# A change to a kernel

A Trainium2 kernel in raw Bass. Each change is traced through the code before it is run; then its result is given, and at the end why.

## The inputs

From the reference program:

~~~python
D_MODEL = 1024
BATCH = 1
SEQ = 256
DEPTH = 1
D_FF = 2816
F_GROUPS = 4
F_GROUP_CH = 128
F_WIDTH = F_GROUPS * F_GROUP_CH
DA_HEADS = 4
DA_HEAD_DIM = 64
DA_V_DIM = 2 * DA_HEAD_DIM
QK_WIDTH = DA_HEADS * 2 * DA_HEAD_DIM
V_WIDTH = DA_HEADS * DA_V_DIM
GATE_WIDTH = 2 * D_MODEL
IN_WIDTH = F_WIDTH + 2 * QK_WIDTH + V_WIDTH + GATE_WIDTH
REL_BUCKETS = 32
REL_MAX_DIST = 128
Q_BLOCK = 128
NORM_EPS = 1e-6
SUBLN_EPS = 1e-5
DEPTH_2 = 2
CHUNK = 64
N_A_LAYERS = DEPTH_2 // 2
N_B_LAYERS = DEPTH_2 - N_A_LAYERS
A_WIDTH = 2 * D_MODEL
A_GROUP_LEN = 128
A_HEAD_CH = 128
A_HEADS = A_WIDTH // A_HEAD_CH
B_HEAD_DIM = 64
B_HEADS = D_MODEL // B_HEAD_DIM
B_WIDTH = B_HEADS * B_HEAD_DIM
B_PREV_CHUNKS = 8
B_BAND = (B_PREV_CHUNKS + 1) * CHUNK
B_LEFT_PAD = B_PREV_CHUNKS * CHUNK
REL_CLIP = 256
N_REL = 2 * REL_CLIP + 1
EPS = 1e-6
NEG_INF = -1e30
_drawn_inputs = setup_inputs
def setup_inputs(seed=0):
    out = dict(first_inputs(seed))
    for name, value in second_inputs(seed + 1).items():
        if name != "x":
            out[name + "_2"] = value
    return out
def setup_inputs(seed=0):
    import zlib
    import numpy as np
    out = dict(_drawn_inputs(seed))
    spreads = {}
    factors = {'ffn1_norm': 4.879,
     'mix_norm': 2.947,
     'lambda_k1': 8.0,
     'lambda_q2': 8.0,
     'subln_g': 7.006,
     'ffn2_norm': 6.946,
     'a_norm_g_2': 3.753,
     'a_ln_g_2': 8.0,
     'a_ln_b_2': 8.0,
     'kv_norm_g_2': 8.0,
     'b_norm_g_2': 8.0,
     'final_norm_g_2': 2.843}
    for name, (base, spread) in spreads.items():
        noise = np.random.default_rng([zlib.crc32(name.encode()), seed]).standard_normal(out[name].shape)
        drawn = base * np.exp(spread * noise) if base else spread * noise
        out[name] = __import__('jax').numpy.asarray(drawn.astype(out[name].dtype))
    for name, factor in factors.items():
        out[name] = (out[name] * factor).astype(out[name].dtype)
    return out
~~~

## The kernel

This version passes the check below. Parts that the changes do not touch are left out, as marked.

~~~python
from contextlib import ExitStack
import numpy as np
import concourse.bass as bass
from concourse import mybir
from concourse.alu_op_type import AluOpType as ALU
P = 128
TOK = 256
NT = TOK // P
D = 1024
KD = D // P
BC = 256
FF = 2816
NF = FF // BC
HEADS1, VDIM1, DH = 4, 128, 64
HEADS2 = 16
AW = 2048
CHUNK = 64
NREL2 = 513
LAMBDA_INIT = 0.2
NEG = -1e30
N_FROM = [1, 2, 3, 4, 5, 6, 7, 8, 12, 16, 23, 32, 46, 64, 91]
BUCKETS = list(range(15, -1, -1)) + list(range(17, 32))
STEPS = [1 - n for n in N_FROM[::-1]] + N_FROM
NSTEP = len(STEPS)
BLOCKS = []
# ... lines 26 to 42 left out
NTH = {b: n for n, b in enumerate(BLOCKS)}
NB = len(BLOCKS)
NRAW, NHL = 4, 4
LEAD = 3
# ... lines 47 to 52 left out
UNITS = [(0, 0), (0, 1), (1, 0), (1, 1), (2, 0), (2, 1), (3, 0), (4, 0), (3, 1), (4, 1),
         (5, 0), (5, 1), (6, 0), (6, 1), (7, 0), (7, 1)]
RS_COL = {("norm", g, t): (32 + 2 * g + t, 1) for g in (0, 1) for t in range(NT)}
# ... lines 56 to 59 left out
RS_ORDER = list(RS_COL)
GAINS = ["ffn1_norm", "mix_norm", "ffn2_norm", "final_norm", "a_norm_g_2", "kv_norm_g_2", "b_norm_g_2",
         "final_norm_g_2"]
def rows_done(g, t, half=1):
    return 2 * UNITS.index((g, t)) + half + 1
def squares_done(g, t):
    return 2 * [u for u in UNITS if u[0] != 6].index((g, t)) + 2
SEMS = {
# ... lines 68 to 76 left out
    "silu": "first gate (bank G) -> SA", "act_b": "second gate (bank U) -> SB", "h": "h in SBUF",
    "hh": "hi part of h", "hl": "lo part of h", "gated_f": "Fourier branch gated", "gated_o": "attention branch gated",
    "bias_pos": "positions, bucket table and steps loaded", "bias_rel": "steps of bias_prepare",
    "bias_dve": "VectorE's additions", "bias_mask": "VectorE's masks",
    "bias_tmp": "GpSimd's products", "bias_acc": "GpSimd's additions",
    "lam": "VectorE's steps of lambda", "lam_act": "exponentials of lambda",
    "m_q": "Q -> SBUF", "m_k": "K -> SBUF", "m_v": "V -> SBUF", "m_uf": "Fourier input -> SBUF",
    "m_s": "score banks", "m_add": "bias added", "m_max": "row maxima", "m_neg": "negated maxima",
# ... lines 85 to 101 left out
def build(nc, T, out):
    f32, f32r, i32, bf16 = mybir.dt.float32, mybir.dt.float32r, mybir.dt.int32, mybir.dt.bfloat16
    ACT, AX = mybir.ActivationFunctionType, mybir.AxisListType
    ctx = ExitStack()
    with ctx:
        KB = 1024
        cursor = [-(-nc.sbuf_base // 64) * 64]
        def at(name, cols, dt, offset):
            return nc.alloc_sbuf_tensor_at(name, [P, cols], dt, offset=offset)
        def region(size):
            cursor[0] += -(-size // 32) * 32
            assert cursor[0] <= nc.sbuf_usable_end
            return cursor[0] - -(-size // 32) * 32
        def sb(name, cols, dt=f32):
            return at(name, cols, dt, region(4 * cols))
        RAW = [sb(f"raw{s}", KD * BC) for s in range(NRAW)]
        HI = [sb(f"hi{s}", KD * BC, f32r) for s in range(NHL)]
        LO = [sb(f"lo{s}", KD * BC, f32r) for s in range(NHL)]
        X = sb("residual", NT * D)
        XN = sb("xn", NT * D)
        xn1 = cursor[0] - 4 * D
        HH_LAST, HL_LAST = at("h_hi_last", 512, f32r, xn1), at("h_lo_last", 512, f32r, xn1 + 2 * KB)
        XT = [sb("xT_hi", KD * TOK, f32r), sb("xT_lo", KD * TOK, f32r)]
        GAIN = [sb("gain0", D), sb("gain1", D)]
        SA, SB, H = sb("stage_a", 512), sb("stage_b", 512), sb("h", 512)
        HH, HL = sb("h_hi", 512, f32r), sb("h_lo", 512, f32r)
        IDENT = sb("ident", P)
        ZERO = at("zero", P, bf16, region(2 * P))
        ST = sb("stats", 112)
        HALF = sb("minus_half", 4)
        r0 = region(16 * KB)
        XK = [at("xTk_hi", KD * TOK, f32r, r0), at("xTk_lo", KD * TOK, f32r, r0 + 8 * KB)]
        FT = [at("fourierT_hi", 4 * TOK, f32r, r0), at("fourierT_lo", 4 * TOK, f32r, r0 + 4 * KB)]
        OT = [at("attnT_hi", 4 * TOK, f32r, r0 + 8 * KB), at("attnT_lo", 4 * TOK, f32r, r0 + 12 * KB)]
        VG = at("v_gelu", NT * AW, f32, r0)
        a0 = region(44 * KB)
        B1 = at("bias1", HEADS1 * NT * TOK, f32, a0)
        QT1, KT1 = at("qT1", 512, f32, a0 + 8 * KB), at("kT1", 512, f32, a0 + 10 * KB)
        V1 = [at("v1a", 512, f32, a0 + 12 * KB), at("v1b", 512, f32, a0 + 14 * KB)]
        UF = at("ufT", 512, f32, a0 + 16 * KB)
        CC = at("dft_ch", 256, f32, a0 + 18 * KB)
        CS = at("dft_tok", NT * 2 * TOK, f32, a0 + 19 * KB)
        PT1 = [at("attnT_a", 512, f32, a0 + 23 * KB), at("attnT_b", 512, f32, a0 + 25 * KB)]
        SUBG = at("subln", VDIM1, f32, a0 + 27 * KB)
        LQ = at("lambda_in", 4 * DH, f32, a0 + 27 * KB + 512)
        REL = at("rel", NT * TOK, f32, a0 + 29 * KB)
        BTMP = at("bias_step", 4 * 512, f32, a0 + 31 * KB)
        STAB = at("step_table", NSTEP * 5, f32, a0 + 39 * KB)
        RBI = at("rel_bias", 32 * HEADS1, f32, a0 + 39 * KB + 704)
        POS = at("positions", 3 * TOK + 8, i32, a0 + 40 * KB + 256)
        APAR = at("ln_slices", 3 * BC, f32, a0)
        WS = at("ws", 2 * P, f32, a0 + 3 * KB)
        WT = at("wsT", 2 * P, f32, a0 + 4 * KB)
        VN = at("v_norm", 512, f32, a0 + 5 * KB)
        VL = at("v_ln", 512, f32, a0 + 7 * KB)
        MX = at("mixed", 512, f32, a0 + 9 * KB)
        HB = at("bias2", HEADS2 * TOK, f32, a0)
        PTB = at("probsT1", 4 * 2 * P, f32, a0 + 16 * KB)
        G, U, M, R = [ctx.enter_context(nc.psum_tensor(n, [P, 512], f32)) for n in ("pG", "pU", "pM", "pR")]
        ACC = [ctx.enter_context(nc.psum_tensor(f"pAcc{i}", [P, 512], f32)) for i in range(4)]
        XBANK, XBANK_M = (G, U, M, R), (G, U, R, ACC[0])
        VSUM = ST[:, 96:112]
        S = {n: ctx.enter_context(nc.semaphore("s_" + n)) for n in SEMS}
        full = [ctx.enter_context(nc.semaphore(f"s_full{s}")) for s in range(NRAW)]
        def v3(ap, a):
            return ap.rearrange("p (a c) -> p a c", a=a)
        def fbc(ap, n):
            return ap.unsqueeze(2).broadcast_to([ap.shape[0], ap.shape[1], n])
        def cols_of(w, j):
            return w.rearrange("(k p) c -> p k c", p=P)[:, :, bass.ts(j, BC)]
        def rows_of(w, j):
            return w.rearrange("(n r p) c -> p n r c", r=2, p=P)[:, j, :, :]
        w_in, a_in, w_kv, w_qz = T["w_in"][0], T["a_w_in_2"][0], T["w_kv_2"], T["b_w_qz_2"][0]
        COLS = {("ffn1", "gate"): (T["ffn1_wg"][0], 0), ("ffn1", "up"): (T["ffn1_wu"][0], 0),
# ... lines 176 to 181 left out
        ROWS = {("ffn1", "down"): T["ffn1_wd"][0], ("gates", "wout"): T["w_out"][0], ("ffn2", "down"): T["ffn2_wd"][0],
# ... lines 183 to 198 left out
        def hi(act, n):
            if n < NB:
                act.wait_ge(full[n % NRAW], LANDED[n])
                if n >= NHL:
                    act.wait_ge(S["used"], n - NHL + 1)
                act.activation(HI[n % NHL][:, :], RAW[n % NRAW][:, :], ACT.Copy).then_inc(S["hi"], 1)
        def lo(dve, n):
            if n < NB:
                dve.wait_ge(S["hi"], n + 1)
                dve.tensor_tensor(LO[n % NHL][:, :], RAW[n % NRAW][:, :], HI[n % NHL][:, :].bitcast(f32),
                                  ALU.subtract).then_inc(S["lo"], 1)
        def load_gain(sp, n):
            w = T[GAINS[n]]
            w = w if len(w.shape) == 1 else w[0]
            if n > 1:
                sp.wait_ge(S["xn"], rows_done(n - 2, 1))
            sp.dma_start(GAIN[n % 2][:, :], w.partition_broadcast(P)).then_inc(S[f"gain{n % 2}"], 16)
# ... lines 216 to 228 left out
        def to_tokens(pe, n, bank, x, tiles=range(NT), half_way=0):
            wh, wl = v3(HI[n % NHL][:, :], KD), v3(LO[n % NHL][:, :], KD)
            for t in tiles:
                o = bank[:, t * BC:(t + 1) * BC]
                for k in range(KD):
                    if half_way and k == KD // 2:
                        pe.wait_ge(S["xt_lo"], half_way)
                    xh, xl = (v3(x[c][:, :], KD)[:, k, t * P:(t + 1) * P] for c in range(2))
                    pe.matmul(o, xh, wh[:, k, :], start=(k == 0), stop=False)
                    pe.matmul(o, xh, wl[:, k, :], start=False, stop=False)
                    end = pe.matmul(o, xl, wh[:, k, :], start=False, stop=(k == KD - 1))
            return end
        CONTRACT = {"ffn1": "down", "gates": "wout", "ffn2": "down", "gmlp": "aout", "chunk": "bout"}
        COUNT = {"ffn1": NF, "gates": 4, "ffn2": NF, "gmlp": 8, "chunk": 4}
        def h_parts(ph, i):
            return (HH_LAST, HL_LAST) if i == COUNT[ph] - 1 else (HH, HL)
        def contract(pe, ph, i, tiles=range(NT)):
# ... lines 246 to 263 left out
        def open_acc(pe):
            for b in ACC:
                pe.matmul(b[:, :], ZERO[:, :], ZERO[:, 0:1].broadcast_to([P, 512]), start=True, stop=False,
                          skip_group_check=True)
        def xt_bank(q, b):
            return (ACC if q == 5 else XBANK_M if q in (1, 4) else XBANK)[b]
        def transposes(pe, q, t):
            g = q if q < 3 else q + 1
            for half in range(2):
                b = 2 * t + half
                pe.wait_ge(S["xn"], rows_done(g, t, half))
                for k in range(4):
                    c = t * D + (4 * half + k) * P
                    end = pe.transpose(xt_bank(q, b)[:, k * P:(k + 1) * P], XN[:, c:c + P], IDENT[:, :])
                end.then_inc(S["xt_ps"], 1)
# ... lines 279 to 311 left out
        def m_dft1(pe, j):
            pe.wait_ge(S["m_uf"], j + 1)
            pe.wait_ge(S["const_in"], 16 * 7)
            pe.wait_ge(S["m_v"], j + 1)
            for t, bank in enumerate((M, R)):
                for g in range(2):
                    end = pe.matmul(bank[:, g * 256:(g + 1) * 256], UF[:, g * TOK + t * P:g * TOK + (t + 1) * P],
                                    CC[:, :], start=True, stop=True)
            end.then_inc(S["m_t1_ps"], 1)
        def m_dft2(pe, j):
            pe.wait_ge(S["m_t1a"], j + 1)
            pe.wait_ge(S["m_t1b"], j + 1)
            for g in range(2):
                for n in range(4):
                    t, c = n // 2, n % 2
                    end = pe.matmul(R[:, g * TOK:(g + 1) * TOK],
                                    (SA, SB)[t][:, g * 256 + c * P:g * 256 + (c + 1) * P],
                                    CS[:, (2 * t + c) * TOK:(2 * t + c + 1) * TOK], start=(n == 0), stop=(n == 3))
            end.then_inc(S["m_ft_ps"], 1)
        def m_pT(pe, j):
            for h in range(2):
                pe.wait_ge(S["m_attn"], 4 * j + 2 * h + 2)
                for qt in range(NT):
                    for kt in range(2):
                        end = pe.transpose(ACC[h][:, kt * TOK + qt * P:kt * TOK + (qt + 1) * P],
                                           XN[:, (2 * h + qt) * 512 + kt * P:(2 * h + qt) * 512 + (kt + 1) * P],
                                           IDENT[:, :])
                end.then_inc(S["m_pT_ps"], 1)
        PVB, OTB = (U, ACC[2]), (ACC[3], ACC[3])
        def m_pv(pe, j):
            pe.wait_ge(S["m_pT"], 2 * j + 2)
            pe.wait_ge(S["m_k"], 2)
            for qt in range(NT):
                for h in range(2):
                    for kt in range(2):
                        end = pe.matmul(PVB[j][:, (2 * qt + h) * P:(2 * qt + h + 1) * P],
                                        PT1[h][:, kt * TOK + qt * P:kt * TOK + (qt + 1) * P],
                                        V1[j][:, kt * BC + h * P:kt * BC + (h + 1) * P], start=(kt == 0), stop=(kt == 1))
            end.then_inc(S["m_pv"], 1)
        def m_oT(pe, j):
            pe.wait_ge(S["m_onn"], 4 * j + 4)
            if j:
                pe.wait_ge(S["m_oT_lo"], j)
            for qt in range(NT):
                for h in range(2):
                    end = pe.transpose(OTB[j][:, h * TOK + qt * P:h * TOK + (qt + 1) * P],
                                       H[:, (2 * qt + h) * P:(2 * qt + h + 1) * P], IDENT[:, :])
            end.then_inc(S["m_oT"], 1)
# ... lines 360 to 497 left out
        def b_pT(pe, i):
            pe.wait_ge(S["b_rcp"], i + 1)
            for bank, heads in ((G, (0, 1)), (U, (2, 3))):
                for c, h in enumerate(heads):
                    for kt in range(2):
                        end = pe.transpose(bank[:, (2 * c + kt) * P:(2 * c + kt + 1) * P],
                                           XN[:, h * TOK + kt * P:h * TOK + (kt + 1) * P], IDENT[:, :])
                end.then_inc(S["b_pT_ps"], 1)
            for h in range(4):
                end = pe.transpose(R[:, h * P:(h + 1) * P], XN[:, D + h * P:D + (h + 1) * P], IDENT[:, :])
            end.then_inc(S["b_pT_ps"], 1)
        def b_pv(pe, i):
            pe.wait_ge(S["b_pTa"], 2 * (i + 1))
            pe.wait_ge(S["b_pTb"], i + 1)
            for h in range(4):
                pe.matmul(R[:, h * DH:(h + 1) * DH], GAIN[0][:, 512 + h * P:512 + (h + 1) * P],
                          XN[:, 1536 + h * DH:1536 + (h + 1) * DH], start=True, stop=True)
                for kt in range(2):
                    end = pe.matmul(R[:, BC + h * DH:BC + (h + 1) * DH], PTB[:, (2 * h + kt) * P:(2 * h + kt + 1) * P],
                                    XN[:, 1536 + kt * BC + h * DH:1536 + kt * BC + (h + 1) * DH],
                                    start=(kt == 0), stop=(kt == 1))
            end.then_inc(S["b_pv"], 1)
        def b_ozT(pe, i):
            pe.wait_ge(S["b_ozz"], i + 1)
            for r in range(2):
                for qt in range(NT):
                    end = pe.transpose(R[:, r * TOK + qt * P:r * TOK + (qt + 1) * P],
                                       H[:, qt * BC + r * P:qt * BC + (r + 1) * P], IDENT[:, :])
            end.then_inc(S["b_ozT"], 1)
# ... lines 527 to 575 left out
        def half_row(t, c):
            return slice(t * D + c * 512, t * D + (c + 1) * 512)
        def square(act, g, t, c):
            act.activation(SA[:, :] if (t, c) == (1, 0) else XN[:, half_row(t, c)], X[:, half_row(t, c)], ACT.Square,
                           scale=D ** -0.5,
                           accum_out=ST[:, 4 * g + 2 * t + c:4 * g + 2 * t + c + 1]).then_inc(S["ssq"], 1)
        def variance(dve, g, t):
            dve.wait_ge(S["ssq"], squares_done(g, t))
            c = RS_COL["norm", g, t][0]
            k = 4 * g + 2 * t
            dve.tensor_scalar(ST[:, c:c + 1], ST[:, k:k + 1], ST[:, k + 1:k + 2], 1e-6, ALU.add,
                              ALU.add).then_inc(S["var"], 1)
        def power(pool, what):
            c, w = RS_COL[what]
            pool.wait_ge(S["var"], RS_ORDER.index(what) + 1)
            pool.tensor_tensor(ST[:, c:c + w], ST[:, c:c + w], HALF[:, 0:w], ALU.pow).then_inc(S["rsqrt"], 1)
        def rows(dve, g, t, dst, rstd_of=None):
            what = ("norm", g if rstd_of is None else rstd_of, t)
            c = RS_COL[what][0]
            dve.wait_ge(S["rsqrt"], RS_ORDER.index(what) + 1)
            dve.wait_ge(S[f"gain{g % 2}"], 16 * (g // 2 + 1))
            for n in range(2):
                dve.scalar_tensor_tensor(out=dst[:, half_row(t, n)], in0=X[:, half_row(t, n)], scalar=ST[:, c:c + 1],
                                         in1=GAIN[g % 2][:, n * 512:(n + 1) * 512], op0=ALU.mult,
                                         op1=ALU.mult).then_inc(S["xn"], 1)
        def add_acc(dve, t, c, scale):
            dve.scalar_tensor_tensor(out=X[:, half_row(t, c)], in0=ACC[2 * t + c][:, :], scalar=scale,
                                     in1=X[:, half_row(t, c)], op0=ALU.mult, op1=ALU.add).then_inc(S["res"], 1)
        def xt_dst(x, b):
            t, half = b // 2, b % 2
            return v3(x[:, :], KD)[:, 4 * half:4 * half + 4, t * P:(t + 1) * P]
        def xt_hi(act, q, x, b):
            act.wait_ge(S["xt_ps"], 4 * q + b + 1)
            act.activation(xt_dst(x[0], b), v3(xt_bank(q, b)[:, :], 4), ACT.Copy).then_inc(S["xt_hi"], 1)
        def xt_lo(dve, q, x, b):
            dve.wait_ge(S["xt_hi"], 4 * q + b + 1)
            dve.tensor_tensor(xt_dst(x[1], b), v3(xt_bank(q, b)[:, :], 4), xt_dst(x[0], b).bitcast(f32),
                              ALU.subtract).then_inc(S["xt_lo"], 1)
        def h_hi(act, ph, i):
            if 0 < i < COUNT[ph] - 1:
                act.wait_ge(S["used"], NTH[ph, CONTRACT[ph], i - 1] + 1)
            act.wait_ge(S["h"], H0[ph] + i + 1)
            act.activation(h_parts(ph, i)[0][:, :], H[:, :], ACT.Copy).then_inc(S["hh"], 1)
        def act_norm(act, r, g, q=None, x=None):
            for t, c in ((0, 0), (0, 1), (1, 0), (1, 1)):
                if q is not None and (t, c) == (1, 0):
                    xt_hi(act, q, x, 0)
                act.wait_ge(S["res"], 4 * r + 2 * t + c + 1)
                square(act, g, t, c)
            if q is not None:
                for b in range(1, 4):
                    xt_hi(act, q, x, b)
        def act_ffn(act, ph):
            for i in range(NF):
                n = NTH[ph, "gate", i]
                act.wait_ge(S["used"], n + 1)
                if H0[ph] + i:
                    act.wait_ge(S["h"], H0[ph] + i)
                act.activation(SA[:, :], G[:, :], ACT.Silu).then_inc(S["silu"], 1)
                hi(act, n + LEAD)
                if i in (0, NF - 1):
                    h_hi(act, ph, i)
                hi(act, n + 1 + LEAD)
                if i:
                    if i < NF - 1:
                        h_hi(act, ph, i)
                    hi(act, n + 2 + LEAD)
            hi(act, NTH[ph, "down", NF - 1] + LEAD)
        def m_softmax_act(act, j):
            for b in range(4):
                act.wait_ge(S["m_neg"], 2 * j + b // 2 + 1)
                for s in range(2):
                    o = XN[:, b * 512 + s * TOK:b * 512 + (s + 1) * TOK]
                    act.activation(o, o, ACT.Exp, bias=ST[:, 80 + 2 * b + s:81 + 2 * b + s],
                                   accum_out=ST[:, 88 + 2 * b + s:89 + 2 * b + s]).then_inc(S["m_exp"], 1)
        def t1_act(act, n):
            act.wait_ge(S["m_t1_ps"], n)
            act.activation(SA[:, :], M[:, :], ACT.Copy).then_inc(S["m_t1a"], 1)
            act.activation(SB[:, :], R[:, :], ACT.Copy).then_inc(S["m_t1b"], 1)
        def m_pT_act(act, j):
            if j:
                act.wait_ge(S["m_pv"], j)
            act.wait_ge(S["m_pT_ps"], 2 * j + 1)
            act.activation(PT1[0][:, :], ACC[0][:, :], ACT.Copy).then_inc(S["m_pT"], 1)
            act.wait_ge(S["m_pT_ps"], 2 * j + 2)
            act.activation(PT1[1][:, :], ACC[1][:, :], ACT.Copy).then_inc(S["m_pT"], 1)
        def ft_act(act, j):
            act.wait_ge(S["m_ft_ps"], j + 1)
            act.activation(FT[0][:, 2 * j * TOK:2 * (j + 1) * TOK], R[:, :], ACT.Copy).then_inc(S["m_ft_hi"], 1)
        def oT_act(act, j):
            act.wait_ge(S["m_oT"], j + 1)
            act.activation(OT[0][:, 2 * j * TOK:2 * (j + 1) * TOK], OTB[j][:, :], ACT.Copy).then_inc(S["m_oT_hi"], 1)
        def m_q_act(act, j):
            act.wait_ge(S["used"], NTH["mixin", "q", j] + 1)
            if j:
                act.wait_ge(S["m_s"], 4 * j)
            act.activation(QT1[:, :], G[:, :], ACT.Copy, scale=DH ** -0.5).then_inc(S["m_q"], 1)
        def m_k_act(act, j):
            act.wait_ge(S["used"], NTH["mixin", "k", j] + 1)
            act.activation(KT1[:, :], U[:, :], ACT.Copy).then_inc(S["m_k"], 1)
        def m_v_act(act, j):
            act.wait_ge(S["used"], NTH["mixin", "v", j] + 1)
            act.activation(V1[j][:, :], M[:, :], ACT.Copy).then_inc(S["m_v"], 1)
        def m_uf_act(act, j):
            act.wait_ge(S["used"], NTH["mixin", "uf", j] + 1)
            if j:
                act.wait_ge(S["m_ssq"], j)
            act.activation(UF[:, :], R[:, :], ACT.Copy).then_inc(S["m_uf"], 1)
        def act_mixin(act):
            act.wait_ge(S["lam"], 4)
# ... lines 686 to 777 left out
        def b_pT_act(act, i):
            act.wait_ge(S["b_pT_ps"], 3 * i + 1)
            act.activation(PTB[:, 0:512], G[:, :], ACT.Copy).then_inc(S["b_pTa"], 1)
            act.wait_ge(S["b_pT_ps"], 3 * i + 2)
            act.activation(PTB[:, 512:1024], U[:, :], ACT.Copy).then_inc(S["b_pTa"], 1)
        def h_hi_chunk(act, i):
            act.wait_ge(S["b_ozT"], i + 1)
            if 0 < i < 3:
                act.wait_ge(S["used"], NTH["chunk", "bout", i - 1] + 1)
            act.activation(h_parts("chunk", i)[0][:, :], R[:, :], ACT.Copy).then_inc(S["hh"], 1)
# ... lines 788 to 826 left out
        def h_lo(dve, ph, i):
            dve.wait_ge(S["hh"], H0[ph] + i + 1)
            a, b = h_parts(ph, i)
            dve.tensor_tensor(b[:, :], H[:, :], a[:, :].bitcast(f32), ALU.subtract).then_inc(S["hl"], 1)
        def dve_residual(dve, r, g, ph, scale, dst):
            for b in range(3):
                dve.wait_ge(S["acc_end"], 3 * r + b + 1)
                add_acc(dve, b // 2, b % 2, scale)
                if b == 1:
                    variance(dve, g, 0)
                    rows(dve, g, 0, dst)
                    if g == 3:
                        variance(dve, 4, 0)
                        rows(dve, 4, 0, XN)
            dve.wait_ge(S["used"], NTH[ph, CONTRACT[ph], COUNT[ph] - 1] + 1)
            add_acc(dve, 1, 1, scale)
        def dve_norm1(dve, q, g, x):
            xt_lo(dve, q, x, 0)
            variance(dve, g, 1)
            xt_lo(dve, q, x, 1)
            rows(dve, g, 1, XN)
            xt_lo(dve, q, x, 2)
            xt_lo(dve, q, x, 3)
        def bias_prepare(dve):
            dve.wait_ge(S["bias_pos"], 64)
            kh, kl = POS[:, TOK:2 * TOK], POS[:, 2 * TOK:3 * TOK]
            q0 = 3 * TOK
            dve.tensor_scalar(kh, POS[:, 0:TOK], 12, None, ALU.arith_shift_right).then_inc(S["bias_rel"], 1)
            dve.tensor_scalar(kl, POS[:, 0:TOK], 4095, None, ALU.bitwise_and).then_inc(S["bias_rel"], 1)
            dve.tensor_scalar(POS[:, q0 + 2:q0 + 4], POS[:, q0:q0 + 2], 12, None,
                              ALU.arith_shift_right).then_inc(S["bias_rel"], 1)
            dve.tensor_scalar(POS[:, q0 + 4:q0 + 6], POS[:, q0:q0 + 2], 4095, None,
                              ALU.bitwise_and).then_inc(S["bias_rel"], 1)
            dve.wait_ge(S["bias_rel"], 4)
            dve.tensor_copy(ST[:, 96:100], POS[:, q0 + 2:q0 + 6]).then_inc(S["bias_rel"], 1)
            dve.wait_ge(S["bias_rel"], 5)
            for t in range(NT):
                dve.tensor_scalar(BTMP[:, t * TOK:(t + 1) * TOK], kh, ST[:, 96 + t:97 + t], 4096.0, ALU.subtract,
                                  ALU.mult).then_inc(S["bias_rel"], 1)
            dve.wait_ge(S["bias_rel"], 7)
            for t in range(NT):
                dve.scalar_tensor_tensor(out=REL[:, t * TOK:(t + 1) * TOK], in0=kl, scalar=ST[:, 98 + t:99 + t],
                                         in1=BTMP[:, t * TOK:(t + 1) * TOK], op0=ALU.subtract,
                                         op1=ALU.add).then_inc(S["bias_rel"], 1)
            rises = STAB[:, 0:4 * NSTEP]
            h4 = HEADS1
            n = len(N_FROM)
            low = RBI[:, 0:(n + 1) * h4]
            dve.tensor_tensor(v3(rises[:, 0:n * h4], n), v3(low[:, 0:n * h4], n)[:, ::-1, :],
                              v3(low[:, h4:], n)[:, ::-1, :], ALU.subtract).then_inc(S["bias_rel"], 1)
            dve.tensor_tensor(rises[:, n * h4:(n + 1) * h4], RBI[:, 17 * h4:18 * h4], RBI[:, 0:h4],
                              ALU.subtract).then_inc(S["bias_rel"], 1)
            dve.tensor_tensor(rises[:, (n + 1) * h4:NSTEP * h4], RBI[:, 18 * h4:32 * h4], RBI[:, 17 * h4:31 * h4],
                              ALU.subtract).then_inc(S["bias_rel"], 1)
        BIAS_REL = 12
        POOL_HEAD = HEADS1 - 1
        POOL_ALSO = [s for s in range(NSTEP) if s % 3 == 2]
        BIAS_DVE = 3 * (NSTEP + 1) - len(POOL_ALSO)
        def bias_rows(h):
            return B1[:, :].rearrange("p (t h k) -> p t h k", t=NT, h=HEADS1)[:, :, h, :]
        def bias_start(dve):
            dve.wait_ge(S["bias_rel"], BIAS_REL)
            for h in range(POOL_HEAD):
                c = BUCKETS[0] * HEADS1 + h
                dve.tensor_scalar(bias_rows(h), v3(REL[:, :], NT), 0.0, RBI[:, c:c + 1], ALU.mult,
                                  ALU.add).then_inc(S["bias_dve"], 1)
        def bias_step(dve, s):
            if s >= NSTEP:
                return
            mask = BTMP[:, 512:1024]
            dve.wait_ge(S["bias_dve"], 3 * (s + 1) - len([k for k in POOL_ALSO if k < s]))
            dve.tensor_scalar(mask, REL[:, :], STAB[:, 4 * NSTEP + s:4 * NSTEP + s + 1], None,
                              ALU.is_ge).then_inc(S["bias_mask"], 1)
            dve.wait_ge(S["bias_mask"], s + 1)
            for h in range(POOL_HEAD - (s in POOL_ALSO)):
                dve.scalar_tensor_tensor(out=bias_rows(h), in0=v3(mask, NT), scalar=STAB[:, 4 * s + h:4 * s + h + 1],
                                         in1=bias_rows(h), op0=ALU.mult, op1=ALU.add).then_inc(S["bias_dve"], 1)
        LAM = 64
        def lambda_dve(dve):
            dve.wait_ge(S["const_in"], 16 * 7)
            for n in range(2):
                a = LQ[:, 2 * n * DH:(2 * n + 1) * DH]
                dve.tensor_tensor(a, a, LQ[:, (2 * n + 1) * DH:(2 * n + 2) * DH], ALU.mult).then_inc(S["lam"], 1)
            dve.wait_ge(S["lam"], 2)
            for n in range(2):
                dve.tensor_reduce(ST[:, LAM + n:LAM + n + 1], LQ[:, 2 * n * DH:(2 * n + 1) * DH], AX.X,
                                  ALU.add).then_inc(S["lam"], 1)
            dve.wait_ge(S["lam_act"], 1)
            dve.tensor_tensor(ST[:, LAM + 4:LAM + 5], ST[:, LAM + 3:LAM + 4], ST[:, LAM + 2:LAM + 3],
                              ALU.subtract).then_inc(S["lam"], 1)
            dve.wait_ge(S["lam"], 5)
            dve.tensor_scalar(ST[:, LAM + 5:LAM + 6], ST[:, LAM + 4:LAM + 5], -LAMBDA_INIT, None,
                              ALU.add).then_inc(S["lam"], 1)
            dve.tensor_scalar(SUBG[:, :], SUBG[:, :], 1.0 - LAMBDA_INIT, None, ALU.mult).then_inc(S["lam"], 1)
        def dve_ffn(dve, ph):
            for i in range(NF):
                n = NTH[ph, "gate", i]
                if ph == "ffn1":
                    if i == 0:
                        bias_prepare(dve)
                    else:
                        bias_step(dve, 3 * (i - 1))
                lo(dve, n + LEAD)
                dve.wait_ge(S["used"], n + 2)
                dve.wait_ge(S["silu"], H0[ph] + i + 1)
                if H0[ph] + i:
                    dve.wait_ge(S["hl"], H0[ph] + i)
                dve.tensor_tensor(H[:, :], U[:, :], SA[:, :], ALU.mult).then_inc(S["h"], 1)
                if i in (0, NF - 1):
                    h_lo(dve, ph, i)
                if ph == "ffn1":
                    if i == 0:
                        bias_start(dve)
                    else:
                        bias_step(dve, 3 * (i - 1) + 1)
                if i < NF - 1:
                    lo(dve, n + 1 + LEAD)
                if i:
                    if i < NF - 1:
                        h_lo(dve, ph, i)
                    if ph == "ffn1":
                        bias_step(dve, 3 * (i - 1) + 2)
                    if i < NF - 1:
                        lo(dve, n + 2 + LEAD)
                    else:
                        lo(dve, n + 1 + LEAD)
        def m_softmax_dve(dve, j):
            if j:
                dve.wait_ge(S["m_pT_ps"], 2 * j)
            dve.wait_ge(S["bias_dve"], BIAS_DVE)
            if j:
                dve.wait_ge(S["bias_acc"], BIAS_ACC)
            for h in range(2):
                sc = v3(XN[:, h * D:(h + 1) * D], 4)
                for st in range(2):
                    dve.wait_ge(S["m_s"], 4 * j + 2 * h + st + 1)
                    dve.tensor_tensor(sc[:, st::2, :], v3(ACC[2 * h + st][:, :], NT), bias_rows(2 * j + h),
                                      ALU.add).then_inc(S["m_add"], 1)
                dve.wait_ge(S["m_add"], 4 * j + 2 * h + 2)
                mx = ST[:, 80 + 4 * h:84 + 4 * h]
                dve.tensor_reduce(mx, sc, AX.X, ALU.max).then_inc(S["m_max"], 1)
                dve.wait_ge(S["m_max"], 2 * j + h + 1)
                dve.tensor_scalar(mx, mx, -1.0, None, ALU.mult).then_inc(S["m_neg"], 1)
        def m_attn_dve(dve, j):
            dve.wait_ge(S["m_exp"], 8 * j + 8)
# ... lines 972 to 977 left out
            for b in range(4):
                e1, e2 = XN[:, b * 512:b * 512 + TOK], XN[:, b * 512 + TOK:(b + 1) * 512]
                dve.wait_ge(S["m_c2"], 4 * j + b + 1)
                dve.tensor_scalar(e2, e2, ST[:, 89 + 2 * b:90 + 2 * b], None, ALU.mult).then_inc(S["m_t2"], 1)
                dve.wait_ge(S["m_t2"], 4 * j + b + 1)
                dve.scalar_tensor_tensor(out=e1, in0=e1, scalar=ST[:, 88 + 2 * b:89 + 2 * b], in1=e2, op0=ALU.mult,
                                         op1=ALU.add).then_inc(S["m_attn"], 1)
        def ft_dve(dve, j):
            sl = slice(2 * j * TOK, 2 * (j + 1) * TOK)
            dve.wait_ge(S["m_ft_hi"], j + 1)
            dve.tensor_tensor(FT[1][:, sl], R[:, :], FT[0][:, sl].bitcast(f32), ALU.subtract).then_inc(S["m_ft_lo"], 1)
        def onorm_dve(dve, j):
# ... lines 990 to 997 left out
            r = ST[:, 74:78]
            dve.tensor_reduce(r, v3(UF[:, :], 4), AX.X, ALU.add).then_inc(S["m_ssq"], 1)
            dve.wait_ge(S["m_ssq"], j + 1)
            dve.tensor_scalar(r, r, 1.0 / VDIM1, 1e-5, ALU.mult, ALU.add).then_inc(S["var"], 1)
            dve.wait_ge(S["rsqrt"], RS_ORDER.index(("head", j)) + 1)
            for c in range(4):
                o = H[:, c * P:(c + 1) * P]
                dve.scalar_tensor_tensor(out=o, in0=o, scalar=ST[:, 74 + c:75 + c], in1=SUBG[:, :], op0=ALU.mult,
                                         op1=ALU.mult).then_inc(S["m_onn"], 1)
        def oT_dve(dve, j):
            sl = slice(2 * j * TOK, 2 * (j + 1) * TOK)
            dve.wait_ge(S["m_oT_hi"], j + 1)
            dve.tensor_tensor(OT[1][:, sl], OTB[j][:, :], OT[0][:, sl].bitcast(f32),
                              ALU.subtract).then_inc(S["m_oT_lo"], 1)
# ... lines 1012 to 1126 left out
        def b_after_v(dve, i):
# ... lines 1128 to 1139 left out
            dve.tensor_tensor(v3(XN[:, D:1536], 4)[:, :, ::-1], v3(R[:, :], 4)[:, :, ::-1], hb[:, :, 0:P],
                              ALU.add).then_inc(S["b_add"], 1)
            dve.wait_ge(S["b_add"], 3 * i + 3)
            dve.tensor_reduce(ST[:, 84:88], v3(XN[:, D:1536], 4), AX.X, ALU.max).then_inc(S["b_max"], 1)
            dve.wait_ge(S["b_max"], 2 * i + 2)
            dve.tensor_scalar(ST[:, 84:88], ST[:, 84:88], -1.0, None, ALU.mult).then_inc(S["b_neg"], 1)
        def b_oz_dve(dve, i):
            dve.wait_ge(S["b_pv"], i + 1)
            for t in range(NT):
                inv = ST[:, 92 - 4 * t:96 - 4 * t]
                dve.tensor_tensor(v3(H[:, t * BC:(t + 1) * BC], 4), v3(R[:, t * BC:(t + 1) * BC], 4), fbc(inv, DH),
                                  ALU.mult).then_inc(S["b_oz"], 1)
            dve.wait_ge(S["b_oz"], 2 * (i + 1))
            dve.wait_ge(S["b_sz"], i + 1)
            dve.tensor_tensor(H[:, :], H[:, :], SA[:, :], ALU.mult).then_inc(S["b_ozz"], 1)
        def b_hl_dve(dve, i):
            dve.wait_ge(S["hh"], H0["chunk"] + i + 1)
            a, b = h_parts("chunk", i)
            dve.tensor_tensor(b[:, :], R[:, :], a[:, :].bitcast(f32), ALU.subtract).then_inc(S["hl"], 1)
        def b_pT_dve(dve, i):
            dve.wait_ge(S["b_pT_ps"], 3 * i + 3)
            dve.tensor_copy(GAIN[0][:, 512:1024], R[:, :]).then_inc(S["b_pTb"], 1)
# ... lines 1162 to 1194 left out
                        b_oz_dve(dve, 3)
                        b_hl_dve(dve, 3)
                    lo(dve, n + 4 + LEAD)
        BIAS_ACC = 1 + NSTEP + 1 + len(POOL_ALSO) + 1
        def pool_step(pool, k, s, head, acc):
            tmp = BTMP[:, 0:512]
            pool.wait_ge(S["bias_acc"], 1 + k + (k >= NSTEP))
            pool.tensor_scalar(tmp, REL[:, :], STAB[:, 4 * NSTEP + s:4 * NSTEP + s + 1],
                               STAB[:, 4 * s + head:4 * s + head + 1], ALU.is_ge, ALU.mult).then_inc(S["bias_tmp"], 1)
            pool.wait_ge(S["bias_tmp"], k + 1)
            pool.tensor_tensor(acc, acc, v3(tmp, NT), ALU.add).then_inc(S["bias_acc"], 1)
        def pool_bias(pool):
            pool.wait_ge(S["bias_rel"], BIAS_REL)
            c = BUCKETS[0] * HEADS1 + POOL_HEAD
            pool.tensor_scalar(bias_rows(POOL_HEAD), v3(REL[:, :], NT), 0.0, RBI[:, c:c + 1], ALU.mult,
                               ALU.add).then_inc(S["bias_acc"], 1)
            for s in range(NSTEP):
                pool_step(pool, s, s, POOL_HEAD, bias_rows(POOL_HEAD))
            part2 = v3(BTMP[:, 1024:1536], NT)
            pool.memset(BTMP[:, 1024:1536], 0.0).then_inc(S["bias_acc"], 1)
            for n, s in enumerate(POOL_ALSO):
                if n == len(POOL_ALSO) // 2:
                    power(pool, ("norm", 1, 0))
                    power(pool, ("norm", 1, 1))
                pool_step(pool, NSTEP + n, s, POOL_HEAD - 1, part2)
            pool.wait_ge(S["bias_dve"], BIAS_DVE)
            pool.wait_ge(S["bias_acc"], BIAS_ACC - 1)
            pool.tensor_tensor(bias_rows(POOL_HEAD - 1), bias_rows(POOL_HEAD - 1), part2,
                               ALU.add).then_inc(S["bias_acc"], 1)
        def load_ln_params(pool, i):
            pool.dma_start(APAR[:, :], T["a_par"][i, :].partition_broadcast(P)).then_inc(S["a_par"], 16)
        def load_w_s(pool, i):
            ws = T["a_w_s_2"][0].rearrange("(n h) t s -> t n h s", h=2)
            pool.dma_start(v3(WS[:, :], 2), ws[:, i, :, :]).then_inc(S["a_ws"], 16)
# ... lines 1229 to 1262 left out
        def _(pool):
# ... lines 1264 to 1270 left out
            power(pool, ("norm", 0, 0))
            power(pool, ("norm", 0, 1))
            pool_bias(pool)
            for what in RS_ORDER[4:RS_ORDER.index(("norm", 4, 1)) + 1]:
                power(pool, what)
            pool.wait_ge(S["res"], 12)
            load_ln_params(pool, 0)
            load_w_s(pool, 0)
            power(pool, ("ln",))
            for i in range(8):
# ... lines 1281 to 1285 left out
                pool.wait_ge(S["a_vg"], i + 1)
                pool.tensor_tensor(v3(VL[:, :], NT), v3(VL[:, :], NT), b, ALU.add).then_inc(S["a_vs"], 1)
                if i < 7:
                    pool.wait_ge(S["a_wt_ps"], i + 1)
# ... lines 1290 to 1355 left out
        def _(pe):
            pe.wait_ge(S["ident"], 2)
            pe.wait_ge(S["zeros"], 1)
            pe_ffn(pe, "ffn1", 0)
            pe_mixin(pe)
            pe_gates(pe)
            pe_ffn(pe, "ffn2", 2)
            pe_gmlp(pe)
            pe_chunk(pe)
def kernel(**inputs):
    import concourse.bacc as bacc
    from concourse.bass_utils import run_bass_kernel_spmd
    arrays = {name: np.ascontiguousarray(a) for name, a in inputs.items()}
# ... lines 1369 to 1371 left out
    arrays["dft_ch"] = (np.concatenate([np.cos(ang_c), np.sin(ang_c)], 1) / np.sqrt(P * TOK)).astype(np.float32)
    dft = np.stack([np.cos(ang_t), -np.sin(ang_t)]).reshape(2, NT, P, TOK)
    arrays["dft_tok"] = np.ascontiguousarray(dft.transpose(2, 1, 0, 3)).astype(np.float32)
    arrays["steps"] = np.array(STEPS, np.float32)
    parts = [arrays.pop(name).reshape(AW // BC, BC) for name in ("a_ln_g_2", "a_ln_b_2", "a_b_s_2")]
    arrays["a_par"] = np.concatenate(parts, axis=1)
    nc = bacc.Bacc("TRN2", target_bir_lowering=False, num_devices=1)
    T = {name: nc.dram_tensor("in_" + name, a.shape, mybir.dt.from_np(a.dtype), kind="ExternalInput").ap()
         for name, a in arrays.items()}
    out = nc.dram_tensor("out", (1, TOK, D), mybir.dt.float32, kind="ExternalOutput").ap()
# ... lines 1382 to 1385 left out
~~~

## The check

Each version is built for the chip and then run in the instruction-level simulator with its race detector on. The run must end, and the outputs must be finite and agree with the reference within bounds. A version can fail by a data race, a semaphore race, a deadlock, NaN or inf, wrong values, a read of memory that it has not written, or a refusal by the build. The simulator fills memory that was never written with NaN and refuses most reads of bytes that still belong to an earlier tile.

## Change 1, to the kernel above

~~~diff
--- before.py
+++ after.py
@@ -77,8 +77,8 @@
     "silu": "first gate (bank G) -> SA", "act_b": "second gate (bank U) -> SB", "h": "h in SBUF",
     "hh": "hi part of h", "hl": "lo part of h", "gated_f": "Fourier branch gated", "gated_o": "attention branch gated",
     "bias_pos": "positions, bucket table and steps loaded", "bias_rel": "steps of bias_prepare",
-    "bias_dve": "VectorE's additions", "bias_mask": "VectorE's masks",
-    "bias_tmp": "GpSimd's products", "bias_acc": "GpSimd's additions",
+    "bias_sign": "ScalarE's signs of key - query - step", "bias_prod": "its products of them with the rises",
+    "bias_dve": "VectorE's sums (2 heads a step)", "bias_acc": "GpSimd's additions (2 heads at once)",
     "lam": "VectorE's steps of lambda", "lam_act": "exponentials of lambda",
     "m_q": "Q -> SBUF", "m_k": "K -> SBUF", "m_v": "V -> SBUF", "m_uf": "Fourier input -> SBUF",
     "m_s": "score banks", "m_add": "bias added", "m_max": "row maxima", "m_neg": "negated maxima",
@@ -145,7 +145,10 @@
         SUBG = at("subln", VDIM1, f32, a0 + 27 * KB)
         LQ = at("lambda_in", 4 * DH, f32, a0 + 27 * KB + 512)
         REL = at("rel", NT * TOK, f32, a0 + 29 * KB)
-        BTMP = at("bias_step", 4 * 512, f32, a0 + 31 * KB)
+        BTMP = at("bias_step", 2 * 1024, f32, a0 + 31 * KB)
+        PROD = [BTMP[:, b * 1024:(b + 1) * 1024] for b in range(2)]
+        SGN = [at(f"bias_sign{b}", 512, f32, r0 + b * 2 * KB) for b in range(4)]
+        BASE = at("bias_base", HEADS1, f32, a0 + 43 * KB + 512)
         STAB = at("step_table", NSTEP * 5, f32, a0 + 39 * KB)
         RBI = at("rel_bias", 32 * HEADS1, f32, a0 + 39 * KB + 704)
         POS = at("positions", 3 * TOK + 8, i32, a0 + 40 * KB + 256)
@@ -628,18 +631,25 @@
         def act_ffn(act, ph):
             for i in range(NF):
                 n = NTH[ph, "gate", i]
+                bias = ph == "ffn1" and i > 0
                 act.wait_ge(S["used"], n + 1)
                 if H0[ph] + i:
                     act.wait_ge(S["h"], H0[ph] + i)
                 act.activation(SA[:, :], G[:, :], ACT.Silu).then_inc(S["silu"], 1)
                 hi(act, n + LEAD)
+                if bias:
+                    bias_sign(act, 3 * (i - 1))
                 if i in (0, NF - 1):
                     h_hi(act, ph, i)
                 hi(act, n + 1 + LEAD)
+                if bias:
+                    bias_sign(act, 3 * (i - 1) + 1)
                 if i:
                     if i < NF - 1:
                         h_hi(act, ph, i)
                     hi(act, n + 2 + LEAD)
+                    if bias:
+                        bias_sign(act, 3 * (i - 1) + 2)
             hi(act, NTH[ph, "down", NF - 1] + LEAD)
         def m_softmax_act(act, j):
             for b in range(4):
@@ -878,29 +888,49 @@
                               ALU.subtract).then_inc(S["bias_rel"], 1)
             dve.tensor_tensor(rises[:, (n + 1) * h4:NSTEP * h4], RBI[:, 18 * h4:32 * h4], RBI[:, 17 * h4:31 * h4],
                               ALU.subtract).then_inc(S["bias_rel"], 1)
-        BIAS_REL = 12
-        POOL_HEAD = HEADS1 - 1
-        POOL_ALSO = [s for s in range(NSTEP) if s % 3 == 2]
-        BIAS_DVE = 3 * (NSTEP + 1) - len(POOL_ALSO)
-        def bias_rows(h):
-            return B1[:, :].rearrange("p (t h k) -> p t h k", t=NT, h=HEADS1)[:, :, h, :]
-        def bias_start(dve):
-            dve.wait_ge(S["bias_rel"], BIAS_REL)
-            for h in range(POOL_HEAD):
-                c = BUCKETS[0] * HEADS1 + h
-                dve.tensor_scalar(bias_rows(h), v3(REL[:, :], NT), 0.0, RBI[:, c:c + 1], ALU.mult,
-                                  ALU.add).then_inc(S["bias_dve"], 1)
-        def bias_step(dve, s):
+            first, final = BUCKETS[0] * h4, BUCKETS[-1] * h4
+            dve.tensor_tensor(BASE[:, :], RBI[:, first:first + h4], RBI[:, final:final + h4],
+                              ALU.add).then_inc(S["bias_rel"], 1)
+            dve.wait_ge(S["bias_rel"], 13)
+            dve.tensor_scalar(rises, rises, 0.5, None, ALU.mult).then_inc(S["bias_rel"], 1)
+            dve.tensor_scalar(BASE[:, :], BASE[:, :], 0.5, None, ALU.mult).then_inc(S["bias_rel"], 1)
+        BIAS_REL = 15
+        BIAS_DVE, BIAS_ACC = 2 * NSTEP, NSTEP - 1
+        B1_OF = B1[:, :].rearrange("p (t h k) -> p t h k", t=NT, h=HEADS1)
+        def bias_sign(act, s):
             if s >= NSTEP:
                 return
-            mask = BTMP[:, 512:1024]
-            dve.wait_ge(S["bias_dve"], 3 * (s + 1) - len([k for k in POOL_ALSO if k < s]))
-            dve.tensor_scalar(mask, REL[:, :], STAB[:, 4 * NSTEP + s:4 * NSTEP + s + 1], None,
-                              ALU.is_ge).then_inc(S["bias_mask"], 1)
-            dve.wait_ge(S["bias_mask"], s + 1)
-            for h in range(POOL_HEAD - (s in POOL_ALSO)):
-                dve.scalar_tensor_tensor(out=bias_rows(h), in0=v3(mask, NT), scalar=STAB[:, 4 * s + h:4 * s + h + 1],
-                                         in1=bias_rows(h), op0=ALU.mult, op1=ALU.add).then_inc(S["bias_dve"], 1)
+            act.wait_ge(S["bias_rel"], BIAS_REL)
+            if s >= 4:
+                act.wait_ge(S["bias_dve"], 2 * (s - 3))
+            act.activation(SGN[s % 4][:, :], REL[:, :], ACT.Sign,
+                           bias=STAB[:, 4 * NSTEP + s:4 * NSTEP + s + 1]).then_inc(S["bias_sign"], 1)
+            act.wait_ge(S["bias_sign"], s + 1)
+            if s >= 3:
+                act.wait_ge(S["bias_acc"], s - 2)
+            for h in (2, 3):
+                rise = STAB[:, 4 * s + h:4 * s + h + 1]
+                if s == 0:
+                    act.activation(B1_OF[:, :, h, :], v3(SGN[0][:, :], NT), ACT.Identity, bias=BASE[:, h:h + 1],
+                                   scale=rise).then_inc(S["bias_prod"], 1)
+                else:
+                    act.activation(PROD[s % 2].rearrange("p (t h k) -> p t h k", t=NT, h=2)[:, :, h - 2, :],
+                                   v3(SGN[s % 4][:, :], NT), ACT.Copy, scale=rise).then_inc(S["bias_prod"], 1)
+        def bias_sum(dve, s):
+            if s >= NSTEP:
+                return
+            dve.wait_ge(S["bias_sign"], s + 1)
+            if s:
+                dve.wait_ge(S["bias_dve"], 2 * s)
+            for h in range(2):
+                rise = STAB[:, 4 * s + h:4 * s + h + 1]
+                if s == 0:
+                    dve.tensor_scalar(B1_OF[:, :, h, :], v3(SGN[0][:, :], NT), rise, BASE[:, h:h + 1], ALU.mult,
+                                      ALU.add).then_inc(S["bias_dve"], 1)
+                else:
+                    dve.scalar_tensor_tensor(out=B1_OF[:, :, h, :], in0=v3(SGN[s % 4][:, :], NT), scalar=rise,
+                                             in1=B1_OF[:, :, h, :], op0=ALU.mult,
+                                             op1=ALU.add).then_inc(S["bias_dve"], 1)
         LAM = 64
         def lambda_dve(dve):
             dve.wait_ge(S["const_in"], 16 * 7)
@@ -925,7 +955,7 @@
                     if i == 0:
                         bias_prepare(dve)
                     else:
-                        bias_step(dve, 3 * (i - 1))
+                        bias_sum(dve, 3 * (i - 1))
                 lo(dve, n + LEAD)
                 dve.wait_ge(S["used"], n + 2)
                 dve.wait_ge(S["silu"], H0[ph] + i + 1)
@@ -934,18 +964,15 @@
                 dve.tensor_tensor(H[:, :], U[:, :], SA[:, :], ALU.mult).then_inc(S["h"], 1)
                 if i in (0, NF - 1):
                     h_lo(dve, ph, i)
-                if ph == "ffn1":
-                    if i == 0:
-                        bias_start(dve)
-                    else:
-                        bias_step(dve, 3 * (i - 1) + 1)
+                if ph == "ffn1" and i:
+                    bias_sum(dve, 3 * (i - 1) + 1)
                 if i < NF - 1:
                     lo(dve, n + 1 + LEAD)
                 if i:
                     if i < NF - 1:
                         h_lo(dve, ph, i)
                     if ph == "ffn1":
-                        bias_step(dve, 3 * (i - 1) + 2)
+                        bias_sum(dve, 3 * (i - 1) + 2)
                     if i < NF - 1:
                         lo(dve, n + 2 + LEAD)
                     else:
@@ -960,7 +987,7 @@
                 sc = v3(XN[:, h * D:(h + 1) * D], 4)
                 for st in range(2):
                     dve.wait_ge(S["m_s"], 4 * j + 2 * h + st + 1)
-                    dve.tensor_tensor(sc[:, st::2, :], v3(ACC[2 * h + st][:, :], NT), bias_rows(2 * j + h),
+                    dve.tensor_tensor(sc[:, st::2, :], v3(ACC[2 * h + st][:, :], NT), B1_OF[:, :, 2 * j + h, :],
                                       ALU.add).then_inc(S["m_add"], 1)
                 dve.wait_ge(S["m_add"], 4 * j + 2 * h + 2)
                 mx = ST[:, 80 + 4 * h:84 + 4 * h]
@@ -1195,32 +1222,14 @@
                         b_oz_dve(dve, 3)
                         b_hl_dve(dve, 3)
                     lo(dve, n + 4 + LEAD)
-        BIAS_ACC = 1 + NSTEP + 1 + len(POOL_ALSO) + 1
-        def pool_step(pool, k, s, head, acc):
-            tmp = BTMP[:, 0:512]
-            pool.wait_ge(S["bias_acc"], 1 + k + (k >= NSTEP))
-            pool.tensor_scalar(tmp, REL[:, :], STAB[:, 4 * NSTEP + s:4 * NSTEP + s + 1],
-                               STAB[:, 4 * s + head:4 * s + head + 1], ALU.is_ge, ALU.mult).then_inc(S["bias_tmp"], 1)
-            pool.wait_ge(S["bias_tmp"], k + 1)
-            pool.tensor_tensor(acc, acc, v3(tmp, NT), ALU.add).then_inc(S["bias_acc"], 1)
         def pool_bias(pool):
-            pool.wait_ge(S["bias_rel"], BIAS_REL)
-            c = BUCKETS[0] * HEADS1 + POOL_HEAD
-            pool.tensor_scalar(bias_rows(POOL_HEAD), v3(REL[:, :], NT), 0.0, RBI[:, c:c + 1], ALU.mult,
-                               ALU.add).then_inc(S["bias_acc"], 1)
-            for s in range(NSTEP):
-                pool_step(pool, s, s, POOL_HEAD, bias_rows(POOL_HEAD))
-            part2 = v3(BTMP[:, 1024:1536], NT)
-            pool.memset(BTMP[:, 1024:1536], 0.0).then_inc(S["bias_acc"], 1)
-            for n, s in enumerate(POOL_ALSO):
-                if n == len(POOL_ALSO) // 2:
-                    power(pool, ("norm", 1, 0))
-                    power(pool, ("norm", 1, 1))
-                pool_step(pool, NSTEP + n, s, POOL_HEAD - 1, part2)
-            pool.wait_ge(S["bias_dve"], BIAS_DVE)
-            pool.wait_ge(S["bias_acc"], BIAS_ACC - 1)
-            pool.tensor_tensor(bias_rows(POOL_HEAD - 1), bias_rows(POOL_HEAD - 1), part2,
-                               ALU.add).then_inc(S["bias_acc"], 1)
+            for s in range(1, NSTEP):
+                pool.wait_ge(S["bias_prod"], 2 * (s + 1))
+                if s > 1:
+                    pool.wait_ge(S["bias_acc"], s - 1)
+                pool.tensor_tensor(B1_OF[:, :, 2:4, :], B1_OF[:, :, 2:4, :],
+                                   PROD[s % 2].rearrange("p (t h k) -> p t h k", t=NT, h=2),
+                                   ALU.add).then_inc(S["bias_acc"], 1)
         def load_ln_params(pool, i):
             pool.dma_start(APAR[:, :], T["a_par"][i, :].partition_broadcast(P)).then_inc(S["a_par"], 16)
         def load_w_s(pool, i):
@@ -1372,7 +1381,7 @@
     arrays["dft_ch"] = (np.concatenate([np.cos(ang_c), np.sin(ang_c)], 1) / np.sqrt(P * TOK)).astype(np.float32)
     dft = np.stack([np.cos(ang_t), -np.sin(ang_t)]).reshape(2, NT, P, TOK)
     arrays["dft_tok"] = np.ascontiguousarray(dft.transpose(2, 1, 0, 3)).astype(np.float32)
-    arrays["steps"] = np.array(STEPS, np.float32)
+    arrays["steps"] = 0.5 - np.array(STEPS, np.float32)
     parts = [arrays.pop(name).reshape(AW // BC, BC) for name in ("a_ln_g_2", "a_ln_b_2", "a_b_s_2")]
     arrays["a_par"] = np.concatenate(parts, axis=1)
     nc = bacc.Bacc("TRN2", target_bir_lowering=False, num_devices=1)
~~~

### Trace

1. Hunks in order.
   - SEMS: `bias_mask` and `bias_tmp` go, `bias_sign` and `bias_prod` come; `bias_dve` and `bias_acc` get new meanings.
   - Buffers: BTMP becomes PROD[0..1] of 1024 columns each; SGN[0..3] is laid at r0; BASE at a0 + 43 KB + 512.
   - act_ffn: up to three `bias_sign` calls per trip i > 0 of ffn1.
   - bias_prepare: BASE is formed, rises and BASE are halved, BIAS_REL = 15. `bias_rows`, `bias_start`, `bias_step` are replaced by B1_OF, `bias_sign`, `bias_sum`.
   - dve_ffn: `bias_sum` in the old places, nothing extra at i = 0.
   - m_softmax_dve: B1_OF is read in place of `bias_rows`.
   - Pool: `pool_step` goes; `pool_bias` is a loop of 29 additions, without its two inner `power` calls.
   - Host: `steps` becomes 0.5 - STEPS.

2. Space and names. POS starts at a0 + 40 KB + 256 and holds 776 int32, 3104 bytes, so it ends at a0 + 43 KB + 288. BASE takes 16 bytes from a0 + 43 KB + 512, inside the 44 KB region. PROD keeps BTMP's 8 KB, ending at 39 KB where STAB begins. SGN covers r0 to r0 + 8 KB, inside the 16 KB region shared with XK, FT and VG. Both new semaphores are keys of SEMS, from which S is built. No region grows.

3. bias_rel. The counts are 4 shifts and masks, 1 copy, 2 products, 2 REL writes, 3 rises, making 12; BASE makes 13. `dve.wait_ge(S["bias_rel"], 13)` then orders the halving after the rises and BASE are complete. Two more increments give 15. ScalarE waits 15 before its first Sign, so STAB, BASE and REL are written under those names. VectorE's own reads in `bias_sum(0)` come after `bias_sign` >= 1, which comes after 15.

4. Arithmetic. NSTEP = 15 + 15 = 30. The bias of Sign is 0.5 - step, so sign(rel - step + 0.5) is +1 for an integer rel >= step and -1 otherwise. With half rises and half of (first + final), the sum of rises telescopes from BUCKETS[0] to BUCKETS[-1], so the base is the midpoint. For rel below every step the result is half(first + final) - half(final - first) = first. The values agree with the old form up to rounding.

5. SGN reuse. At s = 4 ScalarE waits `bias_dve` >= 2, which VectorE reaches after both heads of step 0. At s = 15 it waits 24, the count after step 11, whose slot 15 % 4 = 3 is the same. At s = 29 it waits 52, after step 25. ScalarE's own reads of step s - 4 precede: the previous step waited `bias_acc` >= s - 3, which Pool reaches only after the products of step s - 3. The slots are ordered.

6. PROD and B1. Step s writes PROD[s % 2] after `bias_acc` >= s - 2, the count after Pool has read step s - 2: s = 3 waits 1, s = 29 waits 27. Steps 1 and 2 take fresh halves; step 2's half contains the 512 columns that bias_prepare read, done by bias_rel 15. Pool at s waits `bias_prod` >= 2(s + 1): 4 for s = 1, which also covers the initial writes of heads 2 and 3. Its self-wait `s - 1` orders the read-modify-write across trips. VectorE touches heads 0 and 1 only.

7. Does the interleaving of ScalarE and VectorE block? In trip i = 1 ScalarE issues Silu before `bias_sign(0)`; VectorE waits that sign before `lo(n + LEAD)`. `hi(n + LEAD)` needs `used` >= n, and blocks through n + 2 already have their lo from the earlier trip. At trip 10, `bias_sign(29)` needs `bias_dve` 52 and `bias_acc` 27, both from earlier steps. Nothing loops back, so ffn1's bias steps advance.

8. Operands. ScalarE's Sign and Identity take a [P,1] bias, and the Trainium skill allows scale and bias as per-partition pointers. Pool works on SBUF only. The two-input VectorE operands all start at partition 0. Whether the builder takes Copy with a pointer scale is not shown; the instruction itself takes it.

9. The removed Pool block held more than bias work: `power(pool, ("norm", 1, 0))` and `power(pool, ("norm", 1, 1))`. Who computes them now? RS_COL begins with `("norm", g, t)` for g in (0, 1) and t in (0, 1), so RS_ORDER indices 0 to 3 are norm 0 and norm 1, two entries each. The Pool body prints `power(pool, ("norm", 0, 0))`, `power(pool, ("norm", 0, 1))`, `pool_bias(pool)`, then `for what in RS_ORDER[4:...]`. That slice begins after ("norm", 1, 1), and no hunk alters it. The new `pool_bias` contains only waits and tensor_tensor. Indices 2 and 3 therefore have no producer in the printed code.

10. Could the left-out lines 1264 to 1270 supply them? They stand before norm 0's powers, and in the starting version the calls sat inside pool_bias. A second pair there would wait `var` >= 3 before norm 0's row work could be enabled. The diff does not touch these lines.

11. Consequence. After `pool_bias`, `rsqrt` stands at 2. The norm after ffn1 calls `variance(dve, 1, 0)`, raising `var` to 3, then `rows(dve, 1, 0, ...)`, which waits `rsqrt` >= RS_ORDER.index(("norm", 1, 0)) + 1 = 3. Pool's next call is `power(RS_ORDER[4])`, which waits `var` >= 5. VectorE produces `var` 4 and 5 only after its blocked `rows` call. So VectorE waits for Pool's third rsqrt and Pool for VectorE's fifth var. The caller in dve_mixin/dve_ffn's surroundings is partly left out, but any order of the norm-1 rows before index 4's variance gives this same cycle, and `rows` for norm 1 can never see its own power performed.

12. FT later overwrites the SGN slots in the mixer, and the hold-up comes before that. Softmax's `bias_acc` wait of 29 equals the 29 Pool additions.

13. Weighing. The bias pipeline itself traces clean in slots, counts and values. The lost norm-1 powers make a wait that no increment can satisfy, on every schedule, right after ffn1. The forecast is a deadlock between VectorE and GpSimd on `rsqrt` and `var`; a refusal of the scaled Copy is a small alternative.

Verdict before the run: it deadlocks (chance of passing: 4 in 100).

### Result

The version deadlocked.

~~~text
DeadlockException: Deadlock detected!
simulate(): machine quiescent with 40 timeline(s) still parked — deadlock:
  core 0 I-1028: parked on SemWait { wait: SyncWait { sync_type: semaphore, id: 117, ant_name: Some("s_xt_ps"), wait_mode: sem_ge_imm, wait_value: Some(5), wait_reg: None }, receive_overhead_ns: 8 }
  core 0 I-202: parked on SemWait { wait: SyncWait { sync_type: semaphore, id: 101, ant_name: Some("s_lo"), wait_mode: sem_ge_imm, wait_value: Some(35), wait_reg: None }, receive_overhead_ns: 0 }
  core 0 I-2089: parked on SemWait { wait: SyncWait { sync_type: semaphore, id: 115, ant_name: Some("s_rsqrt"), wait_mode: sem_ge_imm, wait_value: Some(3), wait_reg: None }, receive_overhead_ns: 11 }
[cut]
~~~

## Trying a fix

Steps 9 and 11 found it. I-2089, parked on `s_rsqrt` >= 3, is the `rows` wait for `("norm", 1, 0)`; `s_xt_ps` >= 5 and `s_lo` >= 35 likely follow from it. The message is cut. The repair supplies `RS_ORDER[2]` and `RS_ORDER[3]` after `pool_bias`.

~~~diff
--- before.py
+++ after.py
@@ -1281,5 +1281,5 @@
             power(pool, ("norm", 0, 1))
             pool_bias(pool)
-            for what in RS_ORDER[4:RS_ORDER.index(("norm", 4, 1)) + 1]:
+            for what in RS_ORDER[2:RS_ORDER.index(("norm", 4, 1)) + 1]:
                 power(pool, what)
             pool.wait_ge(S["res"], 12)
~~~

The slice now performs both norm-1 powers in the order of `RS_ORDER`, so `rsqrt` reaches 3 and 4 once `var` does. `pool_bias` ends on products issued inside ffn1, at its last trip, and waits for nothing from norm 1, so no new cycle arises. No space or total changes beyond the two restored increments. What remains is a fault hidden later, such as a race where left-out mixer code reuses the region of `SGN`; that is the smaller weight. Chance of passing: 88 in 100.

The patched version passed the check.

The pass confirms that restoring `RS_ORDER[2]` and `RS_ORDER[3]` lets the program end with accepted values; the patched version was not run on a chip. The patch cures the fault, and the only waits it adds are the two restored calls' own waits on `var` (3 and 4). It gives up only the old place of these two powers, inside the bias additions: they now follow all of them. The two powers could also stand alone after `pool_bias(pool)`. The try marked its reading of the other two parked waits as likely.

## Why change 1 failed

The rule is in the code: each wait needs an increment that can still come. Before the change, the two `power` calls at `n == len(POOL_ALSO) // 2` inside the old `pool_bias` gave it, and they made `RS_ORDER[4:...]` a correct continuation. A chip would hang too (not run there): the Trainium skill's page on debugging hangs names unsatisfiable semaphore waits as a usual cause.

The trace in hindsight. The forecast was right. Step 9 decided it by asking who computes the two removed powers, and step 11 gave the cycle. Steps 7, 10 and 11 rested in part on left-out lines: the block order, the start of the GpSimd body, and the callers around `dve_residual`. The message settles the doubt of step 10, since no left-out line supplied the third `rsqrt` increment. The build went through, so step 8's doubt about Copy with a pointer scale is closed as far as the builder goes. The patched version keeps the bias pipeline of steps 3 to 6 unchanged; its simulator pass does not settle the chip.

To carry over. When a rewrite deletes a whole function body, list every call in it that serves something else, and check that a later slice such as `RS_ORDER[4:...]` still starts where the remaining calls stop.
